# Hybrid transformer block: FFN, gated LRU with sliding-window attention, second FFN

A Trainium2 kernel in Tile, and a series of changes to it. Each change is traced through the code, then its result is given.

The kernel runs 512 tokens of width 1024 through an FFN, a mixer of a linear recurrence and windowed attention, and a second FFN. Outside the transposes and `ones`, every fp32 matmul operand is split into a high and a low F32R part, and `mm3` adds three products into a PSUM bank. Weights stream in `worder` order: `wload` fills three `wraw` slots from the SP queue, `wsplit` writes the split into `b8` tiles on ScalarE and VectorE, and `wget` hands them out. The first two FFN blocks use `xt` and `w_first` directly, without the token norm, which `token_scale` supplies later as `rbc`. Generators advanced by `tick()` interleave epilogues with matmuls; Tile's dependencies, the slots of each tag, `tc.manual_schedule()` and `tc.issue_after` order the rest.

## The inputs

The reference program's inputs, by name, type and shape:

~~~text
x: float32 [1, 512, 1024]
ffn1_pre_g: float32 [1, 1024]
ffn1_w_gu: float32 [1, 1024, 5632]
ffn1_w_down: float32 [1, 2816, 1024]
ffn1_post_g: float32 [1, 1024]
mix_pre_g: float32 [1, 1024]
w_in: float32 [1, 1024, 5632]
conv_w: float32 [1, 4, 1024]
conv_b: float32 [1, 1024]
lru_w_a: float32 [1, 16, 64, 64]
lru_b_a: float32 [1, 1024]
lru_w_x: float32 [1, 16, 64, 64]
lru_b_x: float32 [1, 1024]
lru_lambda: float32 [1, 1024]
attn_sinks: float32 [1, 16]
w_proj_lru: float32 [1, 1024, 1024]
w_proj_attn: float32 [1, 1024, 1024]
w_out: float32 [1, 1024, 1024]
mix_post_g: float32 [1, 1024]
ffn2_pre_g: float32 [1, 1024]
ffn2_w_gu: float32 [1, 1024, 5632]
ffn2_w_down: float32 [1, 2816, 1024]
ffn2_post_g: float32 [1, 1024]
~~~

## The kernel

This version passes the check below.

~~~python
from contextlib import ExitStack
import concourse.bass as bass
import concourse.tile as tile
from concourse import mybir
from concourse.masks import make_identity
from concourse._compat import with_exitstack
F32 = mybir.dt.float32
F32R = mybir.dt.float32r
AF = mybir.ActivationFunctionType
ALU = mybir.AluOpType
AX = mybir.AxisListType
PSUM = bass.MemoryType.PSUM
DRAM = bass.MemoryType.DRAM
P = 128
LRU_LAG = (2, 2)
ATT_LAG = (3, 2)
TAILS = (6, 7, 5)
FEATURE_LAG = {"b1": (3, 3, 3, 3), "b2": (3, 3, 3, 4)}
ATT_GATES, ATT_Q1 = (2, 3, 4, 5, 6, 7), (0, 1)
T = 512
NT = T // P
D = 1024
KD = D // P
FF = 2816
KF = FF // P
EPS = 1e-6
NH = 16
NKV = 4
HD = 64
SQRT_2_PI = 0.7978845608028654
GELU_C = 0.044715
@with_exitstack
def hybrid_block_kernel(ctx, tc, x, xt, g1, w_first, gains, gu1, dn1, w_x, w_gate, w_qkv, w_gl, w_ga, w_pl, w_pa,
                        w_o, gu2, dn2, vecs, bd, sinks, rope, mask, out):
    nc = tc.nc
    V, A, G, PE, SP = nc.vector, nc.scalar, nc.gpsimd, nc.tensor, nc.sync
    const = ctx.enter_context(tc.tile_pool(name="const", bufs=1))
    upool = ctx.enter_context(tc.tile_pool(name="upool", bufs=1))
    big = ctx.enter_context(tc.tile_pool(name="big", bufs=15))
    rawp = ctx.enter_context(tc.tile_pool(name="rawp", bufs=3))
    t4p = ctx.enter_context(tc.tile_pool(name="t4p", bufs=5))
    t2p = ctx.enter_context(tc.tile_pool(name="t2p", bufs=10))
    small = ctx.enter_context(tc.tile_pool(name="small", bufs=8))
    psum = ctx.enter_context(tc.tile_pool(name="psum", bufs=8, space=PSUM))
    dram = ctx.enter_context(tc.tile_pool(name="dram", bufs=1, space=DRAM))
    def bank(name):
        return psum.tile([P, 512], F32, name=name, tag="bank")
    def t4(name, dtype=F32):
        return t4p.tile([P, 1024], dtype, name=name, tag="t4")
    def t2(name, dtype=F32):
        return t2p.tile([P, 512], dtype, name=name, tag="t2")
    def b8(name, shape, dtype=F32):
        return big.tile(shape, dtype, name=name, tag="b8")
    def sm(name, n=1):
        return small.tile([P, n], F32, name=name, tag=f"sm{n}")
    worder = []
    for gu, dn in ((gu1, dn1), (gu2, dn2)):
        worder += [gu[j, i] for j in range(2 if gu is gu1 else 0, KF) for i in range(2)]
        worder += [dn[c] for c in range(KF)]
        if gu is gu1:
            worder += [w_x[c] for c in range(4)] + [w_qkv[0, i] for i in range(4)]
            worder += [w_x[c] for c in range(4, 8)] + [w_qkv[1, i] for i in range(4)]
            worder += [w_gate[c] for c in range(8)] + [w_qkv[2, i] for i in range(4)]
            worder += [w[c] for c in range(8) for w in (w_gl, w_pl)]
            worder += [w[c] for c in range(8) for w in (w_ga, w_pa)]
            worder += [w_o[c] for c in range(8)]
    AHEAD = 2
    RAHEAD = 3
    raws = []
    wready = []
    wdma = []
    wpos = [0]
    def wload(upto):
        while len(raws) < min(upto, len(worder)):
            n = len(raws)
            raw = rawp.tile([P, 1024], F32, name=f"wraw{n}", tag="wraw")
            wdma.append(SP.dma_start(raw, worder[n]))
            raws.append(raw)
    def wsplit(upto):
        while len(wready) < min(upto, len(worder)):
            n = len(wready)
            w = b8(f"w{n}", [P, 2, 1024], F32R)
            A.copy(w[:, 0, :], raws[n])
            V.tensor_tensor(out=w[:, 1, :], in0=raws[n], in1=w[:, 0, :].bitcast(F32),
                            op=ALU.subtract)
            wready.append((w[:, 0, :], w[:, 1, :]))
            wload(n + 1 + RAHEAD)
    def wget():
        i = wpos[0]
        wpos[0] += 1
        wsplit(i + 1 + AHEAD)
        return wready[i]
    live = []
    def start(gen):
        n = next(gen, None)
        if n is not None:
            live.append([gen, n])
    def tick():
        for item in list(live):
            item[1] -= 1
            if item[1] <= 0:
                n = next(item[0], None)
                if n is None:
                    live.remove(item)
                else:
                    item[1] = n
    def mm3(o, ah, al, bh, bl, start, stop):
        PE.matmul(o, lhsT=ah, rhs=bh, start=start, stop=False)
        PE.matmul(o, lhsT=ah, rhs=bl, start=False, stop=False)
        PE.matmul(o, lhsT=al, rhs=bh, start=False, stop=stop)
    def gain_pair(i, n, name):
        t = b8(name, [P, 2, D])
        for j in range(n):
            (SP if name == "g_pre1" else A).dma_start(t[:, j, :], gains[i + j].partition_broadcast(P))
        return t[:, 0, :], t[:, 1, :]
    xv = x.rearrange("(t p) d -> t p d", p=P)
    ov = out.rearrange("(t p) d -> t p d", p=P)
    g1v = const.tile([P, KD], F32, name="g1v")
    A.dma_start(g1v, g1)
    first_in = []
    for k in range(KD):
        if k % 2 == 0:
            xw = b8(f"xw{k}", [P, 2, 2, 512])
        xk, wk = xw[:, k % 2, 0, :], xw[:, k % 2, 1, :]
        SP.dma_start(xk, xt[k])
        SP.dma_start(wk, w_first[k])
        first_in.append((xk, wk))
    xin = []
    for t in range(NT):
        wload(min(t + 1, RAHEAD))
        xin.append(b8(f"x_{t}", [P, D]))
        SP.dma_start(xin[t], xv[t])
    ident = const.tile([P, P], F32, name="ident")
    make_identity(nc, ident)
    ones = t2("ones", F32R)[:, :P]
    G.memset(ones.bitcast(F32), 1.0)
    mhalf = const.tile([P, 1], F32, name="mhalf")
    G.memset(mhalf, -0.5)
    def rstd(ms, name):
        r = sm(name)
        G.tensor_tensor(out=r, in0=ms, in1=mhalf, op=ALU.pow)
        return r
    def new_u(name):
        uh = upool.tile([P, KD, T], F32R, name=f"{name}h", tag="uh")
        ul = upool.tile([P, KD, T], F32R, name=f"{name}l", tag="ul")
        return uh, ul
    def normalise(h, un, t, g, name):
        ms = sm(f"{name}ms{t}")
        A.activation(un, h, AF.Square, scale=1.0 / 32.0, accum_out=ms)
        me = sm(f"{name}me{t}")
        V.tensor_scalar_add(me, ms, EPS)
        r = rstd(me, f"{name}r{t}")
        V.scalar_tensor_tensor(out=un, in0=h, scalar=r, in1=g, op0=ALU.mult, op1=ALU.mult)
        return un
    def to_features(un, t, u, name):
        uh, ul = u
        for half in range(2):
            b = bank(f"{name}tp{t}{half}")
            for i in range(4):
                k = 4 * half + i
                PE.transpose(out=b[:, i * P:(i + 1) * P], in_=un[:, k * P:(k + 1) * P], identity=ident)
            bv = b.rearrange("p (k t) -> p k t", k=4)
            sl = (slice(None), slice(4 * half, 4 * half + 4), slice(t * P, (t + 1) * P))
            A.copy(uh[sl], bv)
            V.tensor_tensor(out=ul[sl], in0=bv, in1=uh[sl].bitcast(F32), op=ALU.subtract)
    def post_norm(banks, t, g, rh, scale, name, dst=None):
        ms2 = sm(f"{name}ps{t}", 2)
        res, h = rh[:, 0, :], rh[:, 1, :]
        junk = t4(f"{name}sq{t}")
        cols = (slice(0, 512), slice(512, 1024))
        for i in range(2):
            A.activation(junk[:, cols[i]], banks[i], AF.Square, scale=1.0 / 32.0, accum_out=ms2[:, i:i + 1])
            V.scalar_tensor_tensor(out=h[:, cols[i]], in0=banks[i], scalar=scale, in1=g[:, cols[i]],
                                   op0=ALU.mult, op1=ALU.mult)
        me = sm(f"{name}pe{t}")
        V.tensor_scalar(out=me, in0=ms2[:, 0:1], scalar1=ms2[:, 1:2], scalar2=EPS, op0=ALU.add, op1=ALU.add)
        r = rstd(me, f"{name}pr{t}")
        if dst is None:
            V.scalar_tensor_tensor(out=h, in0=h, scalar=r, in1=res, op0=ALU.mult, op1=ALU.add)
            return h
        for i in range(2):
            V.scalar_tensor_tensor(out=h[:, cols[i]], in0=h[:, cols[i]], scalar=r, in1=res[:, cols[i]],
                                   op0=ALU.mult, op1=ALU.add)
            (SP if i == 0 else A).dma_start(dst[:, cols[i]], h[:, cols[i]])
    def feat_chunk(b, w, u, tok):
        wh, wl = w
        for k in range(KD):
            ks = slice(k * P, (k + 1) * P)
            mm3(b[:, tok], wh[:, ks], wl[:, ks], u[0][:, k, tok], u[1][:, k, tok], k == 0, k == KD - 1)
    ALL = slice(0, T)
    HALVES = (slice(0, T // 2), slice(T // 2, T))
    def first_four(u, name, done):
        first = []
        for i in range(4):
            first.append((wget(), bank(f"{name}{i}")))
        for tok in HALVES:
            for i, (w, b) in enumerate(first):
                feat_chunk(b, w, u, tok)
                tick()
                if tok is HALVES[1]:
                    done(i, b)
    def split_chunk(p, ph, pl, i):
        A.copy(ph[:, i, :], p[:, i, :])
        V.tensor_tensor(out=pl[:, i, :], in0=p[:, i, :], in1=ph[:, i, :].bitcast(F32), op=ALU.subtract)
    def gate_up(u, name, first, rs=None):
        ps = []
        sp = []
        def split(c):
            if c % 4 == 0:
                sp.append((b8(f"{name}ph{c // 4}", [P, 4, T], F32R), b8(f"{name}pl{c // 4}", [P, 4, T], F32R)))
            split_chunk(ps[c // 4], *sp[-1], c % 4)
        def chunk(c):
            if c + 2 < KF and c >= 2:
                split(c + 2)
            return sp[c // 4]
        def tail(j, bg, bu):
            if j % 4 == 0:
                ps.append(b8(f"{name}p{j // 4}", [P, 4, T]))
            s = t2(f"{name}s{j}")
            if rs is not None:
                gs, us = t2(f"{name}gs{j}"), t2(f"{name}us{j}")
                V.tensor_tensor(out=gs, in0=bg, in1=rs(), op=ALU.mult)
                V.tensor_tensor(out=us, in0=bu, in1=rs(), op=ALU.mult)
                bg, bu = gs, us
            A.activation(s, bg, AF.Tanh, scale=0.5)
            V.scalar_tensor_tensor(out=s, in0=s, scalar=1.0, in1=bg, op0=ALU.add, op1=ALU.mult)
            V.scalar_tensor_tensor(out=ps[-1][:, j % 4, :], in0=s, scalar=0.5, in1=bu, op0=ALU.mult, op1=ALU.mult)
        bs = []
        def done(i, b):
            bs.append(b)
            if i % 2 == 1:
                tail(i // 2, bs[i - 1], b)
        first(u, f"{name}f", done)
        for j in range(2, KF):
            bb = []
            for i in range(2):
                w = wget()
                b = bank(f"{name}g{j}{i}")
                feat_chunk(b, w, u, ALL)
                tick()
                bb.append(b)
            tail(j, *bb)
            if j >= KF - 4:
                split(j - KF + 4)
        return chunk
    def token_out(chunk, n, epilogue, name, tail_n):
        banks = {}
        def block(t, c, w, half):
            ph, pl = chunks[c]
            ts_ = slice(t * P, (t + 1) * P)
            if (t, half) not in banks:
                banks[t, half] = bank(f"{name}o{t}{half}")
            ns = slice(half * 512, (half + 1) * 512)
            mm3(banks[t, half], ph[:, c % 4, ts_], pl[:, c % 4, ts_], w[0][:, ns], w[1][:, ns], c == 0, c == n - 1)
        chunks = {}
        tail = []
        for c in range(n):
            w = wget()
            chunks[c] = chunk(c)
            if c < n - tail_n:
                for t in range(NT):
                    for half in range(2):
                        block(t, c, w, half)
                tick()
            else:
                tail.append((c, w))
        for t in range(NT):
            for half in range(2):
                for c, w in tail:
                    block(t, c, w, half)
            start(epilogue(t, (banks[t, 0], banks[t, 1])))
            tick()
    def boundary(src, dst, g_post, g_pre, u, scale, name):
        rhs = []
        def residual():
            t = len(rhs)
            if t < NT:
                rh = b8(f"{name}rh{t}", [P, 2, D])
                A.dma_start(rh[:, 0, :], src[t])
                rhs.append(rh)
        residual()
        residual()
        def epilogue(t, banks):
            residual()
            h = post_norm(banks, t, g_post, rhs[t], scale, f"{name}q", dst[t] if g_pre is None else None)
            if g_pre is None:
                return
            un = normalise(h, t4(f"{name}un{t}"), t, g_pre, f"{name}n")
            A.dma_start(dst[t], h)
            yield FEATURE_LAG[name][t]
            to_features(un, t, u, f"{name}n")
        return epilogue
    u1 = new_u("u1")
    rbc = t2("rbc")
    def token_scale(after):
        dhs = []
        for t in range(NT):
            ms = sm(f"n1ms{t}")
            A.activation(xin[t], xin[t], AF.Square, scale=1.0 / 32.0, accum_out=ms)
            me = sm(f"n1me{t}")
            V.tensor_scalar_add(me, ms, EPS)
            r = rstd(me, f"n1r{t}")
            d = t2(f"n1d{t}")[:, :P]
            V.tensor_scalar_mul(d, ident, r)
            dh = t2(f"n1dd{t}", F32R)[:, :2 * P].rearrange("p (s t) -> p s t", s=2)
            A.copy(dh[:, 0, :], d)
            V.tensor_tensor(out=dh[:, 1, :], in0=d, in1=dh[:, 0, :].bitcast(F32), op=ALU.subtract)
            dhs.append(dh)
        yield 2
        b = bank("rb")
        for t, dh in enumerate(dhs):
            for i in range(2):
                PE.matmul(b[:, t * P:(t + 1) * P], lhsT=ones, rhs=dh[:, i, :], start=i == 0, stop=i == 1)
        A.copy(rbc, b)
        after()
    def first_unscaled(u, name, done):
        bs = [bank(f"{name}{i}") for i in range(4)]
        with tc.manual_schedule():
            for k in range(KD):
                xk, wk = first_in[k]
                if k % 2 == 0:
                    w = b8(f"{name}w{k}", [P, 2, 2, 512], F32R)
                wh, wl = w[:, k % 2, 0, :], w[:, k % 2, 1, :]
                uh, ul = u[0][:, k, :], u[1][:, k, :]
                A.activation(uh, xk, AF.Copy, scale=g1v[:, k:k + 1])
                A.copy(wh, wk)
                V.scalar_tensor_tensor(out=ul, in0=xk, scalar=g1v[:, k:k + 1], in1=uh.bitcast(F32),
                                       op0=ALU.mult, op1=ALU.subtract)
                V.tensor_tensor(out=wl, in0=wk, in1=wh.bitcast(F32), op=ALU.subtract)
                for lw, rx, n in ((wh, uh, 0), (wh, ul, 1), (wl, uh, 2)):
                    for i in range(4):
                        PE.matmul(bs[i], lhsT=lw[:, i * P:(i + 1) * P], rhs=rx, start=k == 0 and n == 0,
                                  stop=k == KD - 1 and n == 2)
        wsplit(2)
        start(token_scale(lambda: [done(i, b) for i, b in enumerate(bs)]))
    chunk1 = gate_up(u1, "f1", first_unscaled, lambda: rbc)
    g_post, g_pre = gain_pair(1, 2, "g_b1")
    u2 = new_u("u2")
    hs = [dram.tile([P, D], F32, name=f"h_spill{t}") for t in range(NT)]
    token_out(chunk1, KF, boundary(xv, hs, g_post, g_pre, u2, 0.5, "b1"), "f1", TAILS[0])
    vec = const.tile([P, 8, KD], F32, name="vec")
    sink = const.tile([P, NH], F32, name="sink")
    cs = const.tile([P, 2, NT, HD // 2], F32, name="cs")
    msk = const.tile([P, 2 * P], F32, name="msk")
    with tc.issue_after(wdma[2 * KF].ins):
        SP.dma_start(vec, vecs)
        SP.dma_start(sink, sinks.partition_broadcast(P))
        SP.dma_start(cs, rope)
        SP.dma_start(msk, mask)
    hb = const.tile([P, 2, KD], F32, name="hb")
    V.tensor_scalar_mul(hb, vec[:, 5:7, :], 0.5)
    lam = vec[:, 7, :]
    sp = const.tile([P, KD], F32, name="sp")
    z = const.tile([P, KD], F32, name="z")
    q2 = const.tile([P, KD], F32, name="q2")
    A.activation(z, lam, AF.Abs)
    A.activation(z, z, AF.Exp, scale=-1.0)
    V.tensor_scalar_add(q2, z, 2.0)
    V.reciprocal(q2, q2)
    V.tensor_tensor(out=z, in0=z, in1=q2, op=ALU.mult)
    V.tensor_tensor(out=q2, in0=z, in1=z, op=ALU.mult)
    V.tensor_scalar_mul(sp, q2, 1.0 / 17.0)
    for d in range(15, 1, -2):
        V.scalar_tensor_tensor(out=sp, in0=sp, scalar=1.0 / d, in1=q2, op0=ALU.add, op1=ALU.mult)
    V.scalar_tensor_tensor(out=sp, in0=sp, scalar=1.0, in1=z, op0=ALU.add, op1=ALU.mult)
    V.tensor_scalar(out=z, in0=lam, scalar1=-1.0, scalar2=0.0, op0=ALU.mult, op1=ALU.max)
    V.scalar_tensor_tensor(out=sp, in0=sp, scalar=2.0, in1=z, op0=ALU.mult, op1=ALU.add)
    nsp = const.tile([P, KD], F32, name="nsp")
    V.tensor_scalar_mul(nsp, sp, -4.0)
    bdt = []
    for i in range(2):
        raw = t4(f"bdraw{i}")
        A.dma_start(raw, bd[i])
        t = b8(f"bd{i}", [P, 2, D], F32R)
        A.copy(t[:, 0, :], raw)
        V.tensor_tensor(out=t[:, 1, :], in0=raw, in1=t[:, 0, :].bitcast(F32), op=ALU.subtract)
        bdt.append(t)
    def lru_chunk(c, b, a4, m4, bx4, last):
        i = c % 4
        xc = t2(f"xc{c}")
        A.activation(xc, b, AF.Identity, scale=vec[:, 3, c:c + 1], bias=vec[:, 4, c:c + 1])
        for s in range(1, 4):
            V.scalar_tensor_tensor(out=xc[:, s:], in0=b[:, :T - s], scalar=vec[:, 3 - s, c:c + 1], in1=xc[:, s:],
                                   op0=ALU.mult, op1=ALU.add)
        xh, xl = t2(f"xch{c}", F32R), t2(f"xcl{c}", F32R)
        A.copy(xh, xc)
        V.tensor_tensor(out=xl, in0=xc, in1=xh.bitcast(F32), op=ALU.subtract)
        yield LRU_LAG[c // 4]
        cb = slice(c * P, (c + 1) * P)
        br, bi = bank(f"r{c}"), bank(f"i{c}")
        mm3(br, bdt[0][:, 0, cb], bdt[0][:, 1, cb], xh, xl, True, True)
        mm3(bi, bdt[1][:, 0, cb], bdt[1][:, 1, cb], xh, xl, True, True)
        tr = t2(f"tr{c}")
        A.activation(tr, br, AF.Tanh, scale=0.5, bias=hb[:, 0, c:c + 1])
        ti = bx4[:, i, :]
        A.activation(ti, bi, AF.Tanh, scale=0.5, bias=hb[:, 1, c:c + 1])
        V.scalar_tensor_tensor(out=ti, in0=ti, scalar=1.0, in1=xc, op0=ALU.add, op1=ALU.mult)
        A.activation(a4[:, i, :], tr, AF.Exp, scale=nsp[:, c:c + 1], bias=nsp[:, c:c + 1])
        A.activation(tr, tr, AF.Tanh, scale=nsp[:, c:c + 1], bias=nsp[:, c:c + 1])
        A.activation(m4[:, i, :], a4[:, i, :], AF.Square)
        V.scalar_tensor_tensor(out=m4[:, i, :], in0=m4[:, i, :], scalar=1.0, in1=tr, op0=ALU.add, op1=ALU.mult)
        if not last:
            return
        yield 1
        V.tensor_scalar_min(m4, m4, 0.0)
        A.activation(m4, m4, AF.Sqrt, scale=-0.25)
        for i in range(4):
            yield 1
            V.tensor_tensor(out=bx4[:, i, :], in0=bx4[:, i, :], in1=m4[:, i, :], op=ALU.mult)
            V.tensor_tensor_scan(out=m4[:, i, :], data0=a4[:, i, :], data1=bx4[:, i, :], initial=0.0,
                                 op0=ALU.mult, op1=ALU.add)
    hl = []
    def x_group(gi):
        a4, m4, bx4 = (b8(f"{n}{gi}", [P, 4, T]) for n in ("la", "lm", "lb"))
        hl.append(m4)
        cr = range(4 * gi, 4 * gi + 4)
        if gi == 0:
            first_four(u2, "x", lambda c, b: start(lru_chunk(c, b, a4, m4, bx4, c == cr[-1])))
        else:
            for c in cr:
                w = wget()
                b = bank(f"x{c}")
                feat_chunk(b, w, u2, ALL)
                tick()
                start(lru_chunk(c, b, a4, m4, bx4, c == cr[-1]))
    def qkv_group(gi, unit=lambda i: None):
        bs = [bank(f"qkv{gi}_{t}") for t in range(NT)]
        for kk in range(4):
            wh, wl = wget()
            for t in range(NT):
                for k2 in range(2):
                    k = 2 * kk + k2
                    ns = slice(k2 * 512, (k2 + 1) * 512)
                    ts_ = slice(t * P, (t + 1) * P)
                    mm3(bs[t], u2[0][:, k, ts_], u2[1][:, k, ts_], wh[:, ns], wl[:, ns], k == 0, k == KD - 1)
            tick()
            unit(kk)
        return bs
    def rotate(b, n, t, name):
        zv = b[:, :n * HD].rearrange("p (h e) -> p h e", e=HD // 2)
        sh = [P, 2 * n, HD // 2]
        za, zb = t2(f"{name}a"), t2(f"{name}b")
        av = za[:, :n * HD].rearrange("p (h e) -> p h e", e=HD // 2)
        bv = zb[:, :n * HD].rearrange("p (h e) -> p h e", e=HD // 2)
        V.tensor_tensor(out=av, in0=zv, in1=cs[:, 0, t:t + 1, :].broadcast_to(sh), op=ALU.mult)
        V.tensor_tensor(out=bv, in0=zv, in1=cs[:, 1, t:t + 1, :].broadcast_to(sh), op=ALU.mult)
        a5 = av.rearrange("p (h two) e -> p h two e", two=2)
        b5 = bv.rearrange("p (h two) e -> p h two e", two=2)
        G.tensor_tensor(out=a5[:, :, 0, :], in0=a5[:, :, 0, :], in1=b5[:, :, 1, :], op=ALU.subtract)
        G.tensor_tensor(out=a5[:, :, 1, :], in0=a5[:, :, 1, :], in1=b5[:, :, 0, :], op=ALU.add)
        return za[:, :n * HD].rearrange("p (h e) -> p h e", e=HD)
    def kv_tile(b, t, kp, vt):
        ko = rotate(b, NKV, t, f"ko{t}")
        ks = t4(f"ks{t}", F32R).rearrange("p (s g u e) -> p s g u e", s=2, g=NKV, u=2)
        kb = ko.rearrange("p g (u e) -> p g u e", u=1).broadcast_to([P, NKV, 2, HD])
        A.copy(ks[:, 0], kb)
        V.tensor_tensor(out=ks[:, 1], in0=kb, in1=ks[:, 0].bitcast(F32), op=ALU.subtract)
        vv = b[:, NKV * HD:].rearrange("p (g e) -> p g e", e=HD)
        A.copy(vt[:, t, :, 0, :], vv)
        V.tensor_tensor(out=vt[:, t, :, 1, :], in0=vv, in1=vt[:, t, :, 0, :].bitcast(F32), op=ALU.subtract)
        yield 1 + t
        for s in range(2):
            b = bank(f"kt{t}{s}")
            for g in range(NKV):
                PE.transpose(out=b[:, g * P:(g + 1) * P],
                             in_=ks[:, s, g].rearrange("p u e -> p (u e)").bitcast(F32), identity=ident)
            for i in range(2):
                bv = b[:, 2 * i * P:(2 * i + 2) * P].rearrange("p (g k) -> p g k", g=2)
                if s == 0:
                    A.copy(kp[i][:, s, t], bv)
                else:
                    V.tensor_copy(kp[i][:, s, t], bv)
    def q_tile(b, t, gi, qt):
        qo = rotate(b, 8, t, f"qo{gi}{t}")
        qs = t4(f"qs{gi}{t}", F32R).rearrange("p (h s e) -> p h s e", h=8, s=2)
        A.copy(qs[:, :, 0, :], qo)
        V.tensor_tensor(out=qs[:, :, 1, :], in0=qo, in1=qs[:, :, 0, :].bitcast(F32), op=ALU.subtract)
        yield 1 + t
        for half in range(2):
            b = bank(f"qtp{gi}{t}{half}")
            for i in range(4):
                PE.transpose(out=b[:, i * P:(i + 1) * P],
                             in_=qs[:, 4 * half + i].rearrange("p s e -> p (s e)").bitcast(F32), identity=ident)
            bv = b.rearrange("p (h k) -> p h k", h=4)
            dst = qt[t // 2][:, t % 2, 4 * half:4 * half + 4, :]
            if half == 0:
                A.copy(dst, bv)
            else:
                V.tensor_copy(dst, bv)
    def attend(g, n, qt, kp, vt, y):
        nm = f"at{g}{n}"
        nk = 1 if n == 0 else 2
        W = nk * P
        tiles = slice(n - nk + 1, n + 1)
        s = t4(f"{nm}s")[:, :4 * W].rearrange("p (h w) -> p h w", h=4)
        mk = msk[:, 2 * P - W:].rearrange("p (o w) -> p o w", o=1).broadcast_to([P, 2, W])
        for half in range(2):
            b = bank(f"{nm}b{half}")
            for i in range(2):
                q = qt[n // 2][:, n % 2, (g % 2) * 4 + 2 * half + i, :]
                o = b[:, i * W:(i + 1) * W].rearrange("p (a k) -> p a k", a=nk)
                for sgn in range(2):
                    PE.matmul(o, lhsT=q, rhs=kp[g // 2][:, sgn, tiles, g % 2, :], start=sgn == 0, stop=sgn == 1)
            V.scalar_tensor_tensor(out=s[:, 2 * half:2 * half + 2, :],
                                   in0=b[:, :2 * W].rearrange("p (h w) -> p h w", h=2), scalar=HD ** -0.5, in1=mk,
                                   op0=ALU.mult, op1=ALU.add)
        sk = sink[:, 4 * g:4 * g + 4]
        mx = sm(f"{nm}m", 4)
        V.reduce_max(mx, s, axis=AX.X)
        V.tensor_tensor(out=mx, in0=mx, in1=sk, op=ALU.max)
        es = sm(f"{nm}e", 4)
        V.tensor_tensor(out=es, in0=sk, in1=mx, op=ALU.subtract)
        V.tensor_scalar_mul(mx, mx, -1.0)
        ss = sm(f"{nm}ss", 4)
        for j in range(4):
            A.activation(s[:, j, :], s[:, j, :], AF.Exp, bias=mx[:, j:j + 1], accum_out=ss[:, j:j + 1])
        A.activation(es, es, AF.Exp)
        V.tensor_tensor(out=ss, in0=ss, in1=es, op=ALU.add)
        V.reciprocal(ss, ss)
        G.tensor_tensor(out=s, in0=s, in1=ss.rearrange("p (h o) -> p h o", o=1).broadcast_to([P, 4, W]), op=ALU.mult)
        yield ATT_LAG[0]
        pt = []
        for kb in range(nk):
            b = bank(f"{nm}t{kb}")
            for j in range(4):
                PE.transpose(out=b[:, j * P:(j + 1) * P], in_=s[:, j, kb * P:(kb + 1) * P], identity=ident)
            ph, pl = t2(f"{nm}ph{kb}", F32R), t2(f"{nm}pl{kb}", F32R)
            A.copy(ph, b)
            V.tensor_tensor(out=pl, in0=b, in1=ph.bitcast(F32), op=ALU.subtract)
            pt.append((ph, pl))
        yield ATT_LAG[1]
        o = bank(f"{nm}o")
        for kb in range(nk):
            v = vt[:, n - nk + 1 + kb, g].rearrange("p s e -> p (s e)")
            for i in range(2):
                PE.matmul(o, lhsT=v, rhs=pt[kb][i], start=kb + i == 0, stop=kb + i == nk)
        r = g % 2
        own, oth = slice(HD * r, HD * r + HD), slice(HD * (1 - r), HD * (1 - r) + HD)
        tmp = t2(f"{nm}c")
        A.copy(tmp[own, :], o[oth, :])
        V.tensor_tensor(out=y[own, :, n * P:(n + 1) * P], in0=o[own, :].rearrange("p (h q) -> p h q", h=4),
                        in1=tmp[own, :].rearrange("p (h q) -> p h q", h=4), op=ALU.add)
    yl = []
    def gate_chunk(c):
        w = wget()
        b = bank(f"gt{c}")
        feat_chunk(b, w, u2, ALL)
        if c % 4 == 0:
            yl.append((b8(f"ylh{c}", [P, 4, T], F32R), b8(f"yll{c}", [P, 4, T], F32R)))
        p = t2(f"gp{c}")
        A.activation(p, b, AF.Square)
        V.scalar_tensor_tensor(out=p, in0=p, scalar=1.0 / GELU_C, in1=b, op0=ALU.add, op1=ALU.mult)
        A.activation(p, p, AF.Tanh, scale=SQRT_2_PI * GELU_C)
        V.scalar_tensor_tensor(out=p, in0=p, scalar=1.0, in1=b, op0=ALU.add, op1=ALU.mult)
        V.scalar_tensor_tensor(out=p, in0=p, scalar=0.5, in1=hl[c // 4][:, c % 4, :], op0=ALU.mult, op1=ALU.mult)
        yh, yo = yl[-1]
        A.copy(yh[:, c % 4, :], p)
        V.tensor_tensor(out=yo[:, c % 4, :], in0=p, in1=yh[:, c % 4, :].bitcast(F32), op=ALU.subtract)
        tick()
    def sig_gate(c, src, name):
        w = wget()
        b = bank(f"{name}g{c}")
        feat_chunk(b, w, u2, ALL)
        s = t2(f"{name}s{c}")
        A.activation(s, b, AF.Tanh, scale=0.5)
        tick()
        wh, wl = wget()
        b = bank(f"{name}p{c}")
        for k in range(KD):
            ks = slice(k * P, (k + 1) * P)
            sh, sl = src[k // 4]
            mm3(b, wh[:, ks], wl[:, ks], sh[:, k % 4, :], sl[:, k % 4, :], k == 0, k == KD - 1)
        tick()
        return s, b
    x_group(0)
    bs = qkv_group(0)
    kp = [b8(f"kp{i}", [P, 2, NT, 2, P], F32R) for i in range(2)]
    vt = b8("vt", [P, NT, NKV, 2, HD], F32R)
    for t in range(NT):
        start(kv_tile(bs[t], t, kp, vt))
    x_group(1)
    def q_group(gi, unit=lambda i: None):
        bs = qkv_group(1 + gi, unit)
        qt = [b8(f"qt{gi}{i}", [P, 2, 8, P], F32R) for i in range(2)]
        for t in range(NT):
            start(q_tile(bs[t], t, gi, qt))
        return qt
    q0 = q_group(0)
    y0 = b8("ya0", [P, 4, T])
    todo = [(g, n) for n in range(NT) for g in range(2)]
    def next_attend(*a):
        if todo:
            g, n = todo.pop(0)
            start(attend(g, n, q0 if g < 2 else q1, kp, vt, y0 if g < 2 else y1))
    for c in range(KD):
        gate_chunk(c)
        if c in ATT_GATES:
            next_attend()
    q1 = q_group(1, lambda i: next_attend() if i in ATT_Q1 else None)
    y1 = b8("ya1", [P, 4, T])
    ya = []
    def split_y(src, name):
        d = b8(f"{name}h", [P, 4, T], F32R), b8(f"{name}l", [P, 4, T], F32R)
        ya.append(d)
        for i in range(4):
            split_chunk(src, *d, i)
            yield 1
    m1 = []
    todo += [(g, n) for n in range(NT) for g in range(2, 4)]
    for c in range(KD):
        s, b = sig_gate(c, yl, "gl")
        if c % 4 == 0:
            m1.append(b8(f"m1{c}", [P, 4, T]))
        V.scalar_tensor_tensor(out=m1[-1][:, c % 4, :], in0=s, scalar=1.0, in1=b, op0=ALU.add, op1=ALU.mult)
        if c == 2:
            start(split_y(y0, "ya0"))
        next_attend()
        if c % 2 == 1:
            next_attend()
    while live:
        tick()
    start(split_y(y1, "ya1"))
    while live:
        tick()
    mg = []
    for c in range(KD):
        s, b = sig_gate(c, ya, "ga")
        if c % 4 == 0:
            mg.append((b8(f"mgh{c}", [P, 4, T], F32R), b8(f"mgl{c}", [P, 4, T], F32R)))
        V.scalar_tensor_tensor(out=s, in0=s, scalar=1.0, in1=b, op0=ALU.add, op1=ALU.mult)
        V.tensor_tensor(out=s, in0=s, in1=m1[c // 4][:, c % 4, :], op=ALU.add)
        mh, ml = mg[-1]
        A.mul(mh[:, c % 4, :], s, 0.5)
        V.scalar_tensor_tensor(out=ml[:, c % 4, :], in0=s, scalar=0.5, in1=mh[:, c % 4, :].bitcast(F32),
                               op0=ALU.mult, op1=ALU.subtract)
    g_post, g_pre = gain_pair(3, 2, "g_b2")
    u3 = new_u("u3")
    hs2 = [dram.tile([P, D], F32, name=f"h2_spill{t}") for t in range(NT)]
    token_out(lambda c: mg[c // 4], KD, boundary(hs, hs2, g_post, g_pre, u3, 1.0, "b2"), "wo", TAILS[1])
    chunk2 = gate_up(u3, "f2", first_four)
    g_post, _ = gain_pair(5, 1, "g_b3")
    token_out(chunk2, KF, boundary(hs2, ov, g_post, None, None, 0.5, "b3"), "f2", TAILS[2])
_VECS = ["conv_b", "lru_b_a", "lru_b_x", "lru_lambda"]
def _layout(inputs):
    import numpy as np
    c = np.ascontiguousarray
    f = {k: np.asarray(v)[0] for k, v in inputs.items()}
    a = {}
    a["x"] = c(f["x"])
    a["xt"] = c(f["x"].T.reshape(KD, P, T))
    a["g1"] = c(f["ffn1_pre_g"].reshape(KD, P).T)
    a["w_first"] = None
    a["gains"] = np.stack([f[n] for n in ("ffn1_pre_g", "ffn1_post_g", "mix_pre_g", "mix_post_g",
                                          "ffn2_pre_g", "ffn2_post_g")])
    def gu(w):
        return c(w.reshape(KD, P, 2, KF, P).transpose(3, 2, 1, 0, 4).reshape(KF, 2, P, D))
    def chunks(w):
        return c(w.reshape(KD, P, KD, P).transpose(2, 1, 0, 3).reshape(KD, P, D))
    a["w_first"] = c(f["ffn1_w_gu"].reshape(KD, P, 2, KF, P)[:, :, :, :2].transpose(0, 1, 3, 2, 4).reshape(KD, P, 512))
    a["gu1"], a["dn1"] = gu(f["ffn1_w_gu"]), c(f["ffn1_w_down"].reshape(KF, P, D))
    w = f["w_in"]
    a["w_x"], a["w_gate"] = chunks(w[:, D:2 * D]), chunks(w[:, :D])
    qkv = np.stack([w[:, 3072:3584], w[:, 2048:2560], w[:, 2560:3072]])
    a["w_qkv"] = c(qkv.reshape(3, 4, 2, P, 512).transpose(0, 1, 3, 2, 4).reshape(3, 4, P, 1024))
    a["w_gl"], a["w_ga"] = chunks(w[:, 3584:4608]), chunks(w[:, 4608:])
    a["w_pl"] = chunks(f["w_proj_lru"])
    wa = f["w_proj_attn"].reshape(2, 2, 4, HD, D).transpose(0, 2, 1, 3, 4).reshape(D, D)
    a["w_pa"] = chunks(wa)
    a["w_o"] = c(f["w_out"].reshape(KD, P, D))
    a["gu2"], a["dn2"] = gu(f["ffn2_w_gu"]), c(f["ffn2_w_down"].reshape(KF, P, D))
    vec = [f["conv_w"][i] for i in range(4)] + [f[n] for n in _VECS]
    a["vecs"] = c(np.stack(vec).reshape(8, KD, P).transpose(2, 0, 1))
    bd = np.zeros((2, 2, HD, KD, 2, HD), np.float32)
    wb = np.stack([f["lru_w_a"], f["lru_w_x"]]).reshape(2, KD, 2, HD, HD)
    for r in range(2):
        bd[:, r, :, :, r, :] = wb[:, :, r].transpose(0, 2, 1, 3)
    a["bd"] = bd.reshape(2, P, D)
    a["sinks"] = f["attn_sinks"]
    half = HD // 2
    inv = (10000.0 ** (-np.arange(half) / half)).astype(np.float32)
    ang = np.arange(T, dtype=np.float32)[:, None] * inv[None, :]
    a["rope"] = c(np.stack([np.cos(ang), np.sin(ang)]).astype(np.float32).reshape(2, NT, P, half).transpose(2, 0, 1, 3))
    qi, si = np.arange(P)[:, None], np.arange(2 * P)[None, :]
    a["mask"] = np.where((si > qi) & (si <= qi + P), 0.0, -1e30).astype(np.float32)
    return a
_OUTS = [((1, 512, 1024), "float32")]
def kernel(**inputs):
    import numpy as _np
    import concourse.bacc as _bacc
    import concourse.tile as _tile
    from concourse import mybir as _mybir
    from concourse.bass_utils import run_bass_kernel_spmd as _run
    nc = _bacc.Bacc("TRN2", target_bir_lowering=False, num_devices=1)
    arrays, args = {}, []
    for name, a in _layout(inputs).items():
        arrays[f"in_{name}_dram"] = a
        args.append(nc.dram_tensor(f"in_{name}_dram", a.shape, _mybir.dt.from_np(a.dtype), kind="ExternalInput").ap())
    shape, dtype = _OUTS[0]
    o = nc.dram_tensor("out_0_dram", shape, _mybir.dt.from_np(_np.dtype(dtype)), kind="ExternalOutput").ap()
    args.append(o[0])
    with _tile.TileContext(nc, schedule_with_timeline_sim=True) as tc:
        hybrid_block_kernel(tc, *args)
    r = _run(nc, [arrays], core_ids=[0])
    return r.results[0]["out_0_dram"]
~~~

## The check

Each version is built for the chip and then run in the instruction-level simulator with its race detector on. The run must end, and the outputs must be finite and agree with the reference within bounds. A version can fail by a data race (a PSUM bank conflict among them), a semaphore race, a deadlock, NaN or inf, wrong values, a read of memory that it has not written, or a refusal by the build. The simulator fills memory that was never written with NaN and refuses most reads of bytes that still belong to an earlier tile. Tile gives a tile its slot at its first write; tiles of one tag take their slots in the order in which the code first writes them, while other ready work may be reordered; a deadlock over slots is found when the kernel is built.

## Change 1, to the kernel above

~~~diff
--- before.py
+++ after.py
@@ -119,15 +119,13 @@
     A.dma_start(g1v, g1)
     first_in = []
     for k in range(KD):
-        if k % 2 == 0:
-            xw = b8(f"xw{k}", [P, 2, 2, 512])
-        xk, wk = xw[:, k % 2, 0, :], xw[:, k % 2, 1, :]
+        xk, wk = t2(f"xk{k}"), t2(f"wk{k}")
         SP.dma_start(xk, xt[k])
         SP.dma_start(wk, w_first[k])
         first_in.append((xk, wk))
     xin = []
     for t in range(NT):
-        wload(min(t + 1, RAHEAD))
+        wload(t + 1)
         xin.append(b8(f"x_{t}", [P, D]))
         SP.dma_start(xin[t], xv[t])
     ident = const.tile([P, P], F32, name="ident")
@@ -292,8 +290,8 @@
         return epilogue
     u1 = new_u("u1")
     rbc = t2("rbc")
-    def token_scale(after):
-        dhs = []
+    def token_scale():
+        b = bank("rb")
         for t in range(NT):
             ms = sm(f"n1ms{t}")
             A.activation(xin[t], xin[t], AF.Square, scale=1.0 / 32.0, accum_out=ms)
@@ -305,34 +303,30 @@
             dh = t2(f"n1dd{t}", F32R)[:, :2 * P].rearrange("p (s t) -> p s t", s=2)
             A.copy(dh[:, 0, :], d)
             V.tensor_tensor(out=dh[:, 1, :], in0=d, in1=dh[:, 0, :].bitcast(F32), op=ALU.subtract)
-            dhs.append(dh)
-        yield 2
-        b = bank("rb")
-        for t, dh in enumerate(dhs):
             for i in range(2):
                 PE.matmul(b[:, t * P:(t + 1) * P], lhsT=ones, rhs=dh[:, i, :], start=i == 0, stop=i == 1)
         A.copy(rbc, b)
-        after()
     def first_unscaled(u, name, done):
         bs = [bank(f"{name}{i}") for i in range(4)]
-        with tc.manual_schedule():
-            for k in range(KD):
-                xk, wk = first_in[k]
-                if k % 2 == 0:
-                    w = b8(f"{name}w{k}", [P, 2, 2, 512], F32R)
-                wh, wl = w[:, k % 2, 0, :], w[:, k % 2, 1, :]
-                uh, ul = u[0][:, k, :], u[1][:, k, :]
-                A.activation(uh, xk, AF.Copy, scale=g1v[:, k:k + 1])
-                A.copy(wh, wk)
-                V.scalar_tensor_tensor(out=ul, in0=xk, scalar=g1v[:, k:k + 1], in1=uh.bitcast(F32),
-                                       op0=ALU.mult, op1=ALU.subtract)
-                V.tensor_tensor(out=wl, in0=wk, in1=wh.bitcast(F32), op=ALU.subtract)
-                for lw, rx, n in ((wh, uh, 0), (wh, ul, 1), (wl, uh, 2)):
-                    for i in range(4):
-                        PE.matmul(bs[i], lhsT=lw[:, i * P:(i + 1) * P], rhs=rx, start=k == 0 and n == 0,
-                                  stop=k == KD - 1 and n == 2)
-        wsplit(2)
-        start(token_scale(lambda: [done(i, b) for i, b in enumerate(bs)]))
+        for k in range(KD):
+            xk, wk = first_in[k]
+            if k % 2 == 0:
+                w = b8(f"{name}w{k}", [P, 2, 2, 512], F32R)
+            wh, wl = w[:, k % 2, 0, :], w[:, k % 2, 1, :]
+            uh, ul = u[0][:, k, :], u[1][:, k, :]
+            A.activation(uh, xk, AF.Copy, scale=g1v[:, k:k + 1])
+            A.copy(wh, wk)
+            V.scalar_tensor_tensor(out=ul, in0=xk, scalar=g1v[:, k:k + 1], in1=uh.bitcast(F32),
+                                   op0=ALU.mult, op1=ALU.subtract)
+            V.tensor_tensor(out=wl, in0=wk, in1=wh.bitcast(F32), op=ALU.subtract)
+            for i in range(4):
+                ks = slice(i * P, (i + 1) * P)
+                mm3(bs[i], wh[:, ks], wl[:, ks], uh, ul, k == 0, k == KD - 1)
+            if k >= KD - 2:
+                wsplit(k - KD + 3)
+        token_scale()
+        for i, b in enumerate(bs):
+            done(i, b)
     chunk1 = gate_up(u1, "f1", first_unscaled, lambda: rbc)
     g_post, g_pre = gain_pair(1, 2, "g_b1")
     u2 = new_u("u2")
~~~

The change loads `xk` and `wk` into `t2` tiles, prefetches a fourth `wraw` tile, runs `token_scale` inline instead of as a delayed generator, and drops `tc.manual_schedule()`. Two things are to be checked: whether the sixteen `xk`/`wk` tiles, `ones` and `rbc` can all obtain the ten `t2` slots in order, and whether `wraw3` and `x_3` can be filled without waiting on each other's later readers.

The first writes of tag `t2` are the sixteen loads `xk0` to `wk7`, then `ones`, then a `d` and a `dh` tile for each `t`, then `rbc` at `A.copy(rbc, b)`. Loads for `k` = 0 to 4 fill the ten slots. `xk5` and `wk5` take the slots of `xk0` and `wk0`, whose four readers need only `g1v`, `u1` and `f1fw0`; `k` = 1 and 2 free four slots for the last four loads. After that `ones`, four `d`, four `dh` and `rbc` make exactly ten tiles for ten slots.

`wraw3` is the fourth tile on three `wraw` slots, so it waits for the two readers of `raws[0]` in `wsplit`, which write `w0`. Tag `b8` runs `x_0` to `x_3`, four `f1fw` tiles, `w0`: ninth of fifteen slots, with no release needed.

`x_3` is fourth there and reads nothing of `wraw3`, so as ready work it may go ahead of that load; the four `x_` loads may likewise go ahead of the loads from `xk5` on, which wait for slots. `f1fw0` follows `x_3`, `w0` follows `f1fw6`, and `wraw3` then gets its slot; no step leads back.

Verdict: it passes the check.

Result: the version passed the check.

## Change 2, to the kernel above

~~~diff
--- before.py
+++ after.py
@@ -230,7 +230,7 @@
             bs.append(b)
             if i % 2 == 1:
                 tail(i // 2, bs[i - 1], b)
-        first(u, f"{name}f", done)
+        first_four(u, f"{name}f", done)
         for j in range(2, KF):
             bb = []
             for i in range(2):
~~~

The change makes `gate_up` always call `first_four` for its first four chunks, in place of the function passed as `first`. Two things are to be checked: whether the first four `wget()` calls in each FFN return the gate and up weights of blocks 0 and 1, and whether `u1` and `rbc` are written before the first FFN's matmuls and `tail` read them.

`worder` lists the first FFN from `range(2 if gu is gu1 else 0, KF)`, so entry 0 is `gu1[2, 0]`; blocks 0 and 1 come from `w_first` and have no entry. The four `wget()` calls of `first_four` therefore take `gu1[2, 0]` to `gu1[3, 1]`, and every later call lies four entries too far on.

The list holds 40 + 22 + 68 + 44 + 22 = 196 entries. Before the last `token_out` the calls now number 44 + 22 + 68 + 44 = 178. That function makes 22 more: `c` = 0 to 17 take entries 178 to 195, and at `c` = 18 `wget` has `i` = 196. `wsplit` stops at `min(upto, len(worder))`, so `return wready[i]` reaches past 196 elements.

`u1` is written only in `first_unscaled`, and `rbc` only in `token_scale`, which that function starts. Neither runs, so `feat_chunk` and `tail` read unwritten tiles, a second fault. The list is exhausted while the code is still being traced, before anything is simulated, so it is met first.

Verdict: the build refuses it.

Result: the version was refused by the build.

~~~text
IndexError: list index out of range
  line 702, in kernel: hybrid_block_kernel(tc, *args)
  line 642, in hybrid_block_kernel: token_out(chunk2, KF, boundary(hs2, ov, g_post, None, None, 0.5, "b3"), "f2", TAILS[2])
  line 258, in token_out: w = wget()
  line 92, in wget: return wready[i]
~~~

## Change 3, on top of change 1

~~~diff
--- before.py
+++ after.py
@@ -130,7 +130,7 @@
         SP.dma_start(xin[t], xv[t])
     ident = const.tile([P, P], F32, name="ident")
     make_identity(nc, ident)
-    ones = t2("ones", F32R)[:, :P]
+    ones = const.tile([P, P], F32R, name="ones")
     G.memset(ones.bitcast(F32), 1.0)
     mhalf = const.tile([P, 1], F32, name="mhalf")
     G.memset(mhalf, -0.5)
@@ -289,7 +289,7 @@
             to_features(un, t, u, f"{name}n")
         return epilogue
     u1 = new_u("u1")
-    rbc = t2("rbc")
+    rbc = const.tile([P, T], F32, name="rbc")
     def token_scale():
         b = bank("rb")
         for t in range(NT):
~~~

The change moves `ones` and `rbc` from rotating `t2` slots to tiles of their own in the `const` pool. Two things are to be checked: whether `ones` and `rbc` are each fully written before the matmuls and `tail` read them, and whether the enlarged `const` pool fits in each SBUF partition beside the other pools.

`G.memset(ones.bitcast(F32), 1.0)` writes all 128 columns of `ones` ahead of the matmuls with `lhsT=ones`. Those fill four column ranges of 128 in bank `rb`, `A.copy(rbc, b)` writes all 512 columns of `rbc`, and `done` calls `tail` after `token_scale()` returns. The contents are ordered.

Each `const` tile has its own space, padded to 32 bytes per partition. `g1v`, `ident`, `ones`, `mhalf` and `rbc` take 32 + 512 + 512 + 32 + 2,048 = 3,136 bytes. `vec`, `sink`, `cs`, `msk`, `hb` and the four `[P, KD]` tiles take 256 + 64 + 1,024 + 1,024 + 64 + 128 = 2,560, which makes 5,696.

`upool` adds 32,768, `big` 15 × 8,192 = 122,880, `rawp` 12,288 and `t4p` 20,480, for 194,112. The Trainium skill, page "SBUF — State Buffer", gives about 208 KiB usable in a partition, 212,992 bytes. No more than 18,880 remain when `t2p` asks for 10 × 2,048 = 20,480, so that pool cannot be placed.

Verdict: the build refuses it.

Result: the version was refused by the build.

~~~text
ValueError: Not enough space for pool "t2p" with 20 kb per partition, max_allocated=0 in MemoryType.SB. There was 18.28125 kb per partition left
  Pool allocated at kernel.py:42
  line 696, in kernel: hybrid_block_kernel(tc, *args)
~~~

## Change 4, on top of change 1

~~~diff
--- before.py
+++ after.py
@@ -130,7 +130,7 @@
         SP.dma_start(xin[t], xv[t])
     ident = const.tile([P, P], F32, name="ident")
     make_identity(nc, ident)
-    ones = t2("ones", F32R)[:, :P]
+    ones = const.tile([P, P], F32R, name="ones")
     G.memset(ones.bitcast(F32), 1.0)
     mhalf = const.tile([P, 1], F32, name="mhalf")
     G.memset(mhalf, -0.5)
~~~

The change allocates `ones` as a `[P, P]` tile in the `const` pool instead of slicing it from a `t2` tile. Two things are to be checked: whether the `const` pool with this tile still fits in each SBUF partition beside the other pools, and whether the `G.memset` of `ones` covers everything the matmuls in `token_scale` read.

With `ones`, the `const` tiles per partition, padded to 32 bytes, are `g1v` 32, `ident` 512, `ones` 512, `mhalf` 32, `vec` 256, `sink` 64, `cs` 1,024, `msk` 1,024, `hb` 64 and four `[P, KD]` tiles 128: 3,648 bytes. `upool` holds two tiles of 16,384, `big` fifteen of 8,192, `rawp` three and `t4p` five of 4,096, `t2p` ten of 2,048. Together that is 3,648 + 32,768 + 122,880 + 12,288 + 20,480 + 20,480 = 212,544.

The Trainium skill, page "SBUF — State Buffer", gives about 208 KiB usable, 212,992 bytes, so no more than 448 remain. `small` comes next. `sm` uses the tags `sm1`, `sm2` and `sm4`, each with eight slots of 32 padded bytes: 3 × 8 × 32 = 768. The pool does not fit.

`G.memset(ones.bitcast(F32), 1.0)` writes 128 partitions by 128 columns, exactly what `lhsT=ones` reads, so the contents are in order. The layout alone stops the build, at `small`.

Verdict: the build refuses it.

Result: the version was refused by the build.

~~~text
ValueError: Not enough space for pool "small" with 0.75 kb per partition, max_allocated=0 in MemoryType.SB. There was 0.28125 kb per partition left
  Pool allocated at kernel.py:43
  line 696, in kernel: hybrid_block_kernel(tc, *args)
~~~

## Change 5, on top of change 1

~~~diff
--- before.py
+++ after.py
@@ -125,7 +125,7 @@
         first_in.append((xk, wk))
     xin = []
     for t in range(NT):
-        wload(t + 1)
+        wload(min(t + 1, RAHEAD))
         xin.append(b8(f"x_{t}", [P, D]))
         SP.dma_start(xin[t], xv[t])
     ident = const.tile([P, P], F32, name="ident")
~~~

The change caps the opening weight prefetch at `RAHEAD` tiles, so the load of `wraw3` is issued from `wsplit` rather than before `x_3`. Two things are to be checked: whether each `raws[n]` has its load issued before `wsplit` reads it, and whether `wraw3` can take its slot once the split of `wraw0` has released it.

The prologue calls `wload` with 1, 2, 3 and 3, so `raws` holds three tiles. `wsplit` handles `n` = 0 at `k` = 6 and `n` = 1 at `k` = 7, and each pass ends with `wload(n + 1 + RAHEAD)`: 4 after the first, 5 after the second. `raws[n]` for `n` up to 2 comes from the prologue, and for larger `n` from pass `n` - 3, whose call reaches `n` + 1. Every read of `raws[n]` therefore finds its load already issued.

`wraw3` is the fourth tile of a tag with three slots. It needs `wraw0` released, whose two readers, `A.copy(w[:, 0, :], raws[n])` and the `V.tensor_tensor` after it, stand before the `wload(4)` that issues it. Both write `w0`, which in tag `b8` follows `x_0` to `x_3` and four `f1fw` tiles: ninth of fifteen slots, so it waits for no release. The `f1fw` tiles are written from `wk` loads that pass through ten `t2` slots, and `k` = 0 to 2 free the six needed for `k` = 5 to 7; the loads of `x_0` to `x_3` wait for no slot and may go ahead of those that wait. `wraw3` gets its slot.

Verdict: it passes the check.

Result: the version passed the check.

## Change 6, on top of change 1

~~~diff
--- before.py
+++ after.py
@@ -119,7 +119,9 @@
     A.dma_start(g1v, g1)
     first_in = []
     for k in range(KD):
-        xk, wk = t2(f"xk{k}"), t2(f"wk{k}")
+        if k % 2 == 0:
+            xw = b8(f"xw{k}", [P, 2, 2, 512])
+        xk, wk = xw[:, k % 2, 0, :], xw[:, k % 2, 1, :]
         SP.dma_start(xk, xt[k])
         SP.dma_start(wk, w_first[k])
         first_in.append((xk, wk))
~~~

The change loads `xk` and `wk` into four shared `b8` tiles instead of sixteen separate `t2` tiles. Two things are to be checked: whether the `xw`, `x_`, `f1fw` and `w` tiles can take the fifteen `b8` slots in code order without a cycle through `wraw3`, and whether the `xw` slices keep every `xk` and `wk` separate until their last read.

Tag `b8` is first written in the order `xw0`, `xw2`, `xw4`, `xw6`, `x_0` to `x_3`, `f1fw0`, `f1fw2`, `f1fw4`, `f1fw6`, `w0`, `w1`. That is fourteen tiles for fifteen slots, so none of them waits for a release. `wraw3` is the fourth tile on three `wraw` slots and waits for the readers of `raws[0]`, which write `w0`. `w0` comes after `x_3` in tag order, and `x_3` needs neither a release nor any data of `wraw3`, so it may be issued ahead of that load. The chain from `wraw3` to `w0` to `f1fw6` to `x_3` ends there. `f1p0` takes the fifteenth slot in `tail`, and `w2` can follow with the slot of an `xw` tile already read.

Each `xw` is `[P, 2, 2, 512]`. `k % 2` picks the pair and the next index picks `xk` or `wk`, so four loads write four disjoint ranges of 512 columns. An even `k` starts a new tile. The slot of `xw0` is released only after the four readers at `k` = 0 and the four at `k` = 1, so no value is overwritten early.

Verdict: it passes the check.

Result: the version passed the check.

## Change 7, to the kernel above

~~~diff
--- before.py
+++ after.py
@@ -127,7 +127,7 @@
         first_in.append((xk, wk))
     xin = []
     for t in range(NT):
-        wload(min(t + 1, RAHEAD))
+        wload(t + 1)
         xin.append(b8(f"x_{t}", [P, D]))
         SP.dma_start(xin[t], xv[t])
     ident = const.tile([P, P], F32, name="ident")
~~~

The change removes the `RAHEAD` cap from the opening prefetch, so a fourth `wraw` load is issued ahead of the load of `x_3`. Two things are to be checked: whether `wraw3` can get one of three `rawp` slots without its release depending on `b8` tiles ordered after `x_3`, and whether `wsplit` still finds each `raws[n]` loaded in `worder` order.

The prologue now calls `wload` with 1, 2, 3 and 4. `wraw0` to `wraw2` fill three `rawp` slots, and `wraw3` waits for the two readers of `raws[0]` in `wsplit(2)`, which write `w0`. Tag `b8` runs four `xw` tiles, `x_0` to `x_3`, four `f1fw` tiles, then `w0`: thirteenth of fifteen, so its slot needs no release, only its turn. `x_3` is eighth, has a free slot and reads nothing of `wraw3`, so it is ready work and may go ahead of the blocked load. The instructions inside `tc.manual_schedule()` read `xw` slices and `g1v` and write `u1` and `f1fw` tiles, which the matmuls take into four banks; none touches `wraw3`. The wait ends at `w0` and does not return.

`wload` takes `n = len(raws)`, loads `worder[n]` and appends, so `raws[n]` always holds entry `n`. In `wsplit` pass 0 ends with `wload(4)`, which finds four tiles and adds none; pass 1 adds `wraw4`, pass 2 `wraw5`. After pass `n` the list has `n` + 4 entries, or all of `worder` near the end, so each pass finds its own tile loaded.

Verdict: it passes the check.

Result: the version passed the check.
